# A change to a kernel

A Trainium2 kernel in raw Bass. Each change is traced through the code before it is run; then its result is given, and at the end why.

## The inputs

From the reference program:

~~~python
D_MODEL = 1024
BATCH = 1
SEQ = 512
DEPTH = 1
CHUNK = 64
Q_BLOCK = 128
HEAD_DIM = 64
N_HEADS_SPARSE = 8
N_HEADS_SB = 8
W_SPARSE = N_HEADS_SPARSE * HEAD_DIM
W_SB = N_HEADS_SB * HEAD_DIM
N_IDX_HEADS = 8
IDX_DIM = 64
INDEX_TOPK = 256
N_BUCKETS = 32
MAX_DISTANCE = 128
D_FF = -(-8 * D_MODEL // (3 * 256)) * 256
RMS_EPS = 1e-6
IN_SIZES = (W_SPARSE, W_SPARSE, W_SPARSE,
            N_IDX_HEADS * IDX_DIM, IDX_DIM, N_IDX_HEADS,
            W_SB, W_SB, W_SB,
            D_MODEL, D_MODEL)
IN_WIDTH = sum(IN_SIZES)
kernel_name = 'hybrid_dsa_stickbreaking_block'
_drawn_inputs = setup_inputs
def setup_inputs(seed: int = 0) -> dict:
    key = jax.random.key(seed)
    ks = jax.random.split(key, 16)
    f32 = jnp.float32
    def w(k, shape, fan_in):
        return jax.random.normal(k, shape, f32) * fan_in ** -0.5
    def gain(k):
        return 1.0 + 0.05 * jax.random.normal(k, (DEPTH, D_MODEL), f32)
    return {
        'x': jax.random.normal(ks[0], (BATCH, SEQ, D_MODEL), f32),
        'w_in': w(ks[1], (DEPTH, D_MODEL, IN_WIDTH), D_MODEL),
        'w_branch_sparse': w(ks[2], (DEPTH, W_SPARSE, D_MODEL), W_SPARSE),
        'w_branch_sb': w(ks[3], (DEPTH, W_SB, D_MODEL), W_SB),
        'w_out': w(ks[4], (DEPTH, D_MODEL, D_MODEL), D_MODEL),
        'w_gate_up': w(ks[5], (DEPTH, D_MODEL, 2 * D_FF), D_MODEL),
        'w_down': w(ks[6], (DEPTH, D_FF, D_MODEL), D_FF),
        'g_pre_mix': gain(ks[7]),
        'g_post_mix': gain(ks[8]),
        'g_pre_ffn': gain(ks[9]),
        'g_post_ffn': gain(ks[10]),
        'rel_bias': 0.5 * jax.random.normal(ks[11], (N_BUCKETS, N_HEADS_SPARSE), f32),
    }
def setup_inputs(seed=0):
    import zlib
    import numpy as np
    out = dict(_drawn_inputs(seed))
    spreads = {}
    factors = {}
    for name, (base, spread) in spreads.items():
        noise = np.random.default_rng([zlib.crc32(name.encode()), seed]).standard_normal(out[name].shape)
        drawn = base * np.exp(spread * noise) if base else spread * noise
        out[name] = __import__('jax').numpy.asarray(drawn.astype(out[name].dtype))
    for name, factor in factors.items():
        out[name] = (out[name] * factor).astype(out[name].dtype)
    return out
~~~

## The kernel

This version passes the check below. Parts that the changes do not touch are left out, as marked.

~~~python
import math
from contextlib import ExitStack
import numpy as np
import concourse.bass as bass
from concourse import mybir
F32 = mybir.dt.float32
F32R = mybir.dt.float32r
ACT = mybir.ActivationFunctionType
ALU = mybir.AluOpType
P = 128
D, S = 1024, 512
KC = D // P
TB = S // P
HD = 64
HEADS = 8
PAIRS = HEADS // 2
# ... lines 17 to 20 left out
EPS = 1e-6
BUCKETS, MAX_DISTANCE = 32, 128
W = HEADS * HD
COL_QA, COL_KA, COL_VA, COL_QI = 0, W, 2 * W, 3 * W
COL_KI = 4 * W
COL_QB = COL_KI + HD + HEADS
COL_KB, COL_VB = COL_QB + W, COL_QB + 2 * W
# ... lines 28 to 35 stand in the diff
T_GA = T_QKA + 2 * PAIRS
T_GB = T_GA + KC
T_BR = T_GB + KC
T_OUT = T_BR + KC
T_UP = T_OUT + KC
T_DOWN = T_UP + 2 * FC
T_END = T_DOWN + FC
PACK = {4: 0, 3: 512, 1: 896, 2: 1024}
TRI = 1280
ALL = 2 * HEADS
FILL = T_BR - T_FILL
GATES = T_GA - T_FILL
READ = PAIRS + 2
LAST = 4
REPLACED = -3.4e38
OUTSIDE = -3.0e38
MASKED = -1.0e30
FIRST_FILL = 16
STEPS = (5, 8, 1)
ROUNDS = TOPK // 8
FIRST_ROUNDS = 11
def fill_range(i, part):
    first = FIRST_FILL + i * sum(STEPS) + sum(STEPS[:part])
# ... lines 59 to 61 left out
def t5_bucket(rel):
    half = BUCKETS // 2
# ... lines 64 to 69 left out
def bias_runs():
    runs = []
    for e in range(383):
        b = t5_bucket(e - 255)
        if runs and runs[-1][0] == b:
            runs[-1][2] = e + 1
        else:
# ... lines 77 to 83 stand in the diff
        return ctx.enter_context(nc.semaphore(name))
    top = [0]
    def sb(name, cols, dt=F32, rows=P):
        shape = [rows] + (list(cols) if isinstance(cols, (list, tuple)) else [cols])
        t = nc.alloc_sbuf_tensor_at(name, shape, dt, offset=base + top[0])
        top[0] += -(-int(np.prod(shape[1:])) * 4 // 32) * 32
        return t
    base = -(-nc.sbuf_base // 512) * 512
    h_hi, h_lo = sb("h_hi", [KC, S], F32R), sb("h_lo", [KC, S], F32R)
    raw = sb("raw", [4, 1024])
    w_hi, w_lo = sb("w_hi", [2, 1024], F32R), sb("w_lo", [2, 1024], F32R)
    ident = sb("ident", P)
    big_ident = sb("big_ident", P, F32R)
    neg_tri = sb("neg_tri", [2, P], F32R)
    rel_in_rows = sb("rel_in_rows", HEADS, rows=BUCKETS)
    sumsq, var, std, rstd = (sb(n, 4 * TB) for n in ("sumsq", "var", "std", "rstd"))
    max8 = sb("max8", [3, 8])
    w_tok = sb("w_tok", [TB, HEADS])
    row_max, neg_max, p_sum, p_inv = (sb(n, [2, TB]) for n in ("row_max", "neg_max", "p_sum", "p_inv"))
    rel_t = sb("rel_t", BUCKETS, rows=HEADS)
    rel_far = sb("rel_far", 1, rows=HEADS)
    top[0] = zone1 = -(-top[0] // 512) * 512
# ... lines 106 to 110 left out
    zone2 = top[0]
    e_buf = sb("e_buf", [2, TRI])
    a_hi, a_lo = sb("a_hi", TRI, F32R), sb("a_lo", TRI, F32R)
    q_twice, k_both = sb("q_twice", [2, S], F32R), sb("k_both", [2, S], F32R)
    q_lo = sb("q_lo", [2, S], F32R)
    v_both = sb("v_both", [2, TB, P], F32R)
    att_rest, att_out = sb("att_rest", S, rows=HD), sb("att_out", S)
    bias_mask = sb("bias_mask", TRI)
    toeplitz = sb("toeplitz", [2, 2 * P])
# ... lines 120 to 139 stand in the diff
    ends = sb("ends", TRI)
    top[0] = zone1
    wo_hi, wo_lo = sb("wo_hi", [LAST, D], F32R), sb("wo_lo", [LAST, D], F32R)
    wu_hi, wu_lo = sb("wu_hi", [2, D], F32R), sb("wu_lo", [2, D], F32R)
    top[0] = zone1
    wd_hi, wd_lo = sb("wd_hi", [LAST, D], F32R), sb("wd_lo", [LAST, D], F32R)
    top[0] = zone1
# ... lines 147 to 152 left out
    top[0] = zone2
    m_hi, m_lo = sb("m_hi", [KC, S], F32R), sb("m_lo", [KC, S], F32R)
    x1 = sb("x1", [TB, D])
    end = max(end, top[0])
    ps = ctx.enter_context(nc.psum_tensor("ps", [P, 8, 512], F32))
    flat = ps[:, :, :].rearrange("p b n -> p (b n)")
    def bank(b, cols=512):
        return ps[:, b, 0:cols]
    Z = [2 * 512, 5 * 512]
    def fill_slot(k):
        return (w3_hi, w3_lo, 0) if k % 3 == 2 else (w_hi, w_lo, k % 3)
    def z(s, a, b):
        return flat[:, Z[s] + a:Z[s] + b]
    f_dram = nc.dram_tensor("f_dram", (HEADS, 384), F32, kind="Internal").ap()
# ... lines 167 to 174 stand in the diff
    acc_free = sem("acc_free")
    squared, var_done, root_done, inverse_done = (
        sems(*(f"{n}{k}" for k in range(4))) for n in ("squared", "var_done", "root_done", "inverse_done"))
    x_normed, block_turned, h_hi_done, h_lo_done = sems("x_normed", "block_turned", "h_hi_done", "h_lo_done")
# ... lines 179 to 186 stand in the diff
    v_done, va_kept, vb_kept = sems("v_done", "va_kept", "vb_kept")
    qk_hi_done, q_lo_done, k_lo_done = sems("qk_hi_done", "q_lo_done", "k_lo_done")
    v_hi_done, v_lo_done, scores_done = sems("v_hi_done", "v_lo_done", "scores_done")
    out_done, o_hi_done, o_lo_done = sems("out_done", "o_hi_done", "o_lo_done")
    att_rest_done, att_out_done = sems("att_rest_done", "att_out_done")
    ends_done, keep_done, beta_done, scan_done = sems("ends_done", "keep_done", "beta_done", "scan_done")
    a_hi_done, a_lo_done = sems("a_hi_done", "a_lo_done")
    bias_mask_done, logits_done, neg_max_done, exp_done = sems("bias_mask_done", "logits_done", "neg_max_done", "exp_done")
    p_inv_done, probs_done, probs_turned = sems("p_inv_done", "probs_done", "probs_turned")
    sigmoid_done, gated, mixed, summed = sems("sigmoid_done", "gated", "mixed", "summed")
    m_hi_done, m_lo_done = sems("m_hi_done", "m_lo_done")
    silu_done, act_done, d_hi_done, d_lo_done = sems("silu_done", "act_done", "d_hi_done", "d_lo_done")
    out_rows = out[0].rearrange("(t p) d -> p t d", p=P)
    x_rows = x[0].rearrange("(t p) d -> p t d", p=P)
    win = w_in[0].rearrange("(c p) n -> p c n", p=P)
    wup = w_gate_up[0].rearrange("(c p) n -> p c n", p=P)
    wbr = [w_branch_sparse[0].rearrange("(c p) n -> p c n", p=P),
           w_branch_sb[0].rearrange("(c p) n -> p c n", p=P)]
    block = ctx.enter_context(nc.Block())
    def at(i, n=1):
# ... lines 207 to 216 stand in the diff
            if not isinstance(d, int) or d >= 1:
                sp.wait_ge(raw_in, d * 32)
            if first:
                first(d, j)
            for u in range(2):
                dst, s = src(raw[:, at((d % 2) * 2 + u), :], j, u)
                sp.dma_start(dst, s).then_inc(raw_in, 16)
        def cols(w, first, step_j, step_u):
            def src(dst, j, u):
                return dst.rearrange("p o (c n) -> p (o c) n", c=KC), w[:, :, at(first + j * step_j + u * step_u, P)]
            return src
# ... lines 228 to 241 stand in the diff
            d2 = dst.rearrange("p o (s n) -> p (o s) n", s=2)
            rows = w_in[0][at((2 * j + u) * P, P), :]
            return d2, rows[:, COL_VA:COL_VA + 2 * (COL_VB - COL_VA)].rearrange(
                "p (s n) -> p s n", s=2)[:, :, 0:W]
        loop(T_V, KC // 2, v_rows)
        sp.wait_ge(f_out, 1)
        sp.dma_start(f_dram, f_bias[:, :]).then_inc(f_out, 16)
        pair(T_FILL // 2, 1, heads_b)
        sp.wait_ge(f_out, 17)
        sp.dma_start(f_copies, f_dram.unsqueeze(1).to_broadcast([HEADS, P, 384])).then_inc(f_out, 16)
        def toeplitz_rows(j):
            if j >= 2:
                sp.wait_ge(bias_mask_done, j - 1)
# ... lines 255 to 258 left out
        sp.wait_ge(f_out, 33)
# ... lines 260 to 282 left out
        def rows(w):
# ... lines 284 to 300 left out
        for t in range(TB - 1):
            sp.wait_ge(y_done[t // 2], t % 2 + 1)
            sp.dma_start(out_rows[:, t, :], x1[:, t, :]).then_inc(stored, 16)
        for n in range(2):
            sp.wait_ge(y_done[n], 3 - n)
            half = slice(n * 512, (n + 1) * 512)
            sp.dma_start(out_rows[:, TB - 1, half], x1[:, TB - 1, half]).then_inc(stored, 16)
        sp.wait_ge(stored, 16 * (TB + 1))
    @block.tensor
    def _(pe):
        mm = nc.tensor.matmul
        def weights(t):
            pe.wait_ge(w_hi_done, t + 1)
            pe.wait_ge(w_lo_done, t + 1)
        def chunk_mms(acc, slot, c, first, last, a_hi_, a_lo_, hi=w_hi, lo=w_lo):
# ... lines 316 to 320 left out
        def proj_part(acc, slot, c0, c1, hi=w_hi, lo=w_lo):
            for c in range(c0, c1):
                ins = chunk_mms(acc, slot, c, c == 0, c == KC - 1, h_hi[:, c, :], h_lo[:, c, :], hi, lo)
            return ins
        def proj_blocks(i, t0, t1):
            hi, lo = (w_hi, w_lo) if i < 2 else (wu_hi, wu_lo)
            for c in range(KC):
# ... lines 328 to 338 stand in the diff
                    ins = mm(bank(2 * t + n), a[:, t * P:(t + 1) * P], w[:, slot, n * 512:(n + 1) * 512],
                             start=first and p == 0, stop=last and p == 2)
            return ins
        def token_tile(slot, act_hi_, act_lo_, first, last, order=range(TB), before=None, signal=None):
            for i, t in enumerate(order):
# ... lines 344 to 349 left out
        def block_by_block(end, hi, lo, acts, ready, before=None, lead=LAST):
            steps = [(t, i) for part in ((0, lead), (lead, LAST)) for t in range(2) for i in range(*part)]
            for t, i in steps + [(t, i) for t in range(2, TB) for i in range(LAST)]:
# ... lines 353 to 355 left out
                if before:
                    before(t, i)
                ins = token_block(t, i, *acts[i], False, i == LAST - 1, hi, lo)
                if t == TB - 1:
                    ins.then_inc(tile_done, 1)
# ... lines 361 to 367 stand in the diff
            ins.then_inc(block_turned, 1)
# ... lines 369 to 432 stand in the diff
        pe.wait_ge(idx_relu, HEADS)
        for c in range(KC):
            weights(T_V + c)
            ins = token_tile(c % 2, h_hi[:, c, :], h_lo[:, c, :], c == 0, c == KC - 1,
                             order=(1, 2, 3, 0) if c == 0 else range(TB), before=v_banks if c == 0 else None,
                             signal=v_done if c == KC - 1 else None)
            ins.then_inc(tile_done, 1)
        def fill(first, end):
            for s in range(first, end):
                k, c = s // KC, s % KC
                if c == 0:
# ... lines 444 to 446 left out
                    else:
                        pe.wait_ge(acc_free, READ + k - 1)
                hi, lo, slot = fill_slot(k)
                ins = proj_part(bank(k % 2), slot, c, c + 1, hi, lo)
                if c == KC - 1:
                    ins.then_inc(tile_done, 1)
# ... lines 453 to 559 left out
        def down(c, u, first, order=range(TB), before=None):
# ... lines 561 to 576 left out
    def _(sc):
        run = nc.scalar.activation
        def split(d, u):
            sc.wait_ge(raw_in, d * 32 + 32)
            if not isinstance(d, int) or d >= 1:
                sc.wait_ge(tile_done, d * 2 + (u - 1))
            run(w_hi[:, at(u), :], raw[:, at((d % 2) * 2 + u), :], ACT.Copy).then_inc(w_hi_done, 1)
# ... lines 584 to 586 left out
        def split_qk(i):
            g, h = i // 2, i % 2
            r = slice(HD * h, HD * h + HD)
            sc.wait_ge(acc_free, 2 * g + (PAIRS + 2))
            if i >= 2:
                sc.wait_ge(scores_done, i - 1)
            run(q_twice[r, h, :], proj[r, 2 * g, :], ACT.Copy).then_inc(qk_hi_done, 1)
            run(k_both[r, h, :], proj[r, 2 * g + 1, :], ACT.Copy).then_inc(qk_hi_done, 1)
            o = slice(HD - HD * h, P - HD * h)
            run(q_twice[o, h, :], proj[r, 2 * g, :], ACT.Copy).then_inc(qk_hi_done, 1)
        def split_v(g):
# ... lines 598 to 601 left out
            first = (g * P + W) % (2 * W)
            run(v_both[:, :, :, 0:HD], v_tok[:, :, first:first + P].rearrange("p t (h d) -> p h t d", h=2),
                ACT.Copy).then_inc(v_hi_done, 1)
        def square(k, t, src, dst):
            run(dst, src, ACT.Square, accum_out=sumsq[:, k * TB + t:k * TB + t + 1]).then_inc(squared[k], 1)
        def root(k, t):
            i = slice(k * TB + t, k * TB + t + 1)
            sc.wait_ge(var_done[k], t + 1)
            run(std[:, i], var[:, i], ACT.Sqrt).then_inc(root_done[k], 1)
# ... lines 611 to 652 stand in the diff
        for h in range(HEADS):
            s = h % 2
            sc.wait_ge(idx_scores, h + 1)
            if h >= 2:
# ... lines 657 to 663 stand in the diff
        for c in range(KC - 1):
            split((T_V + c + 2) // 2, c % 2)
        for t in range(TB):
            if t == TB - 1:
                split(T_FILL // 2, 1)
            sc.wait_ge(*((v_done, t + 1) if t < TB - 1 else (tile_done, T_V + KC)))
            run(v_tok[:, t, 0:W], bank(2 * t), ACT.Copy).then_inc(va_kept, 1)
            run(v_tok[:, t, W:2 * W], bank(2 * t + 1), ACT.Copy).then_inc(vb_kept, 1)
        split_v(0)
        nc.scalar.preload_act_table(ACT.Sigmoid)
        def split_fill(k):
            hi, _, slot = fill_slot(k)
            sc.wait_ge(raw_in, (T_FILL + k) // 2 * 32 + 32)
            sc.wait_ge(tile_done, T_FILL + k - 2)
            run(hi[:, slot, :], raw[:, (T_FILL + k) % 4, :], ACT.Copy).then_inc(w_hi_done, 1)
        def tile_end(k):
            sc.wait_ge(tile_done, T_FILL + k + 1)
            slot = k + 2 if k < GATES else k - GATES
# ... lines 682 to 687 left out
            run(proj[:, slot, :], bank(k % 2), ACT.Copy,
                scale=HD ** -0.5 if k < GATES and k % 2 == 0 else 1.0).then_inc(acc_free, 1)
# ... lines 690 to 813 left out
        for u in range(2):
            sc.wait_ge(tile_done, T_UP + u + 1)
            run(w_hi[:, u, :], raw[:, (T_UP + u) % 4, :], ACT.Copy).then_inc(w_hi_done, 1)
            if u == 0:
                run(silu[:, 0, :], bank(0), ACT.Silu).then_inc(silu_done, 1)
        sc.wait_ge(tile_done, T_UP + 3)
        run(silu[:, 1, :], bank(2), ACT.Silu).then_inc(silu_done, 1)
# ... lines 821 to 830 left out
        for i in range(LAST):
            c = FC - LAST + i
            sc.wait_ge(raw_in, (T_DOWN + c) // 2 * 32 + 32)
            run(wd_hi[:, i, :], raw[:, (T_DOWN + c) % 4, :], ACT.Copy).then_inc(w_hi_done, 1)
            run(h_hi[:, i, :], act[:, c, :], ACT.Copy).then_inc(d_hi_done, 1)
        nc.scalar.preload_act_table(ACT.Sqrt)
        for t in range(TB):
            square_sum(3, t, T_END, TB - 1)
            root(3, t)
# ... lines 840 to 855 stand in the diff
        def split_qk(i, tiles):
            g, h = i // 2, i % 2
            r = slice(HD * h, HD * h + HD)
            gp.wait_ge(w_lo_done, tiles)
            gp.wait_ge(q_lo_done, i + 2)
            gp.wait_ge(qk_hi_done, 3 * i + 1)
            nc.gpsimd.tensor_tensor(q_lo[r, h, :], proj[r, 2 * g, :], q_twice[r, h, :], sub).then_inc(q_lo_done, 1)
            gp.wait_ge(q_lo_done, i + 3)
        def split_v(g):
            gp.wait_ge(v_hi_done, g + 1)
            first = (g * P + W) % (2 * W)
            nc.gpsimd.tensor_tensor(v_both[:, :, :, HD:P], v_tok[:, :, first:first + P].rearrange("p t (h d) -> p h t d", h=2),
                                    v_both[:, :, :, 0:HD], sub).then_inc(v_lo_done, 1)
        def rest_out(i):
            r, chunk = slice(HD * (i % 2), HD * (i % 2) + HD), (i // 2 + PAIRS) % KC
            gp.wait_ge(o_hi_done, i + 1)
            nc.gpsimd.tensor_tensor(o_lo[r, chunk, :], att_out[r, :], o_hi[r, chunk, :], sub).then_inc(o_lo_done, 1)
            gp.wait_ge(o_lo_done, i + 1)
        def bias_and_mask(j):
            gp.wait_ge(toep_in[j % 2], j // 2 * 16 + 16)
            if j:
                gp.wait_ge(logits_done, j)
            else:
                gp.wait_ge(mask_done, 1)
            for b in (3, 2, 0, 1):
                a, near = PACK[b + 1], max(b - 1, 0) * P
                end_ = (b + 1) * P
                skip = 2 * P - (end_ - near)
# ... lines 884 to 899 stand in the diff
        ins.then_inc(f_out, 1)
        for u in range(2):
            split(T_V // 2, u)
        gp.wait_ge(qk_hi_done, 1)
        gp.wait_ge(w_lo_done, T_V + 2)
        for h in range(2):
            if h:
                gp.wait_ge(q_lo_done, h)
            nc.gpsimd.memset(q_lo[HD - HD * h:P - HD * h, h, :].bitcast(F32), 0.0).then_inc(q_lo_done, 1)
        gp.wait_ge(q_lo_done, 2)
# ... lines 910 to 914 left out
        def split_fill(k):
            hi, lo, slot = fill_slot(k)
            gp.wait_ge(w_hi_done, T_FILL + k + 1)
            nc.gpsimd.tensor_tensor(lo[:, slot, :], raw[:, (T_FILL + k) % 4, :], hi[:, slot, :], sub).then_inc(w_lo_done, 1)
# ... lines 919 to 927 left out
        for i in range(ALL):
            first, end = fill_range(i, 0)
# ... lines 930 to 962 left out
        gp.wait_ge(d_lo_done, 4 * LAST)
        for i in range(LAST):
            t = T_END - LAST + i
            gp.wait_ge(w_hi_done, t + 1)
            nc.gpsimd.tensor_tensor(wd_lo[:, i, :], raw[:, t % 4, :], wd_hi[:, i, :], sub).then_inc(w_lo_done, 1)
        for t, cols in ((0, D), (1, D), (TB - 1, 512)):
            gp.wait_ge(y_normed, TB + t + 1)
            nc.gpsimd.tensor_tensor(x1[:, t, 0:cols], x1[:, t, 0:cols], y_buf[:, t, 0:cols], ALU.add).then_inc(y_done[0], 1)
    @block.vector
    def _(ve):
        stt, tt, ts = nc.vector.scalar_tensor_tensor, nc.vector.tensor_tensor, nc.vector.tensor_scalar
        sub = ALU.subtract
        def variance(k, t):
            i = slice(k * TB + t, k * TB + t + 1)
            ve.wait_ge(squared[k], t + 1)
            ts(var[:, i], sumsq[:, i], 1.0 / D, EPS, ALU.mult, ALU.add).then_inc(var_done[k], 1)
        def inverse(k, t):
            i = slice(k * TB + t, k * TB + t + 1)
            ve.wait_ge(root_done[k], t + 1)
            nc.vector.reciprocal(rstd[:, i], std[:, i]).then_inc(inverse_done[k], 1)
            ve.wait_ge(inverse_done[k], t + 1)
        def scale_rows(k, t, dst, src, gain):
# ... lines 985 to 1032 stand in the diff
            for b in (3, 2, 1):
                a, n = PACK[b + 1], (b + 1) * P
                src, w = relu_buf[:, h % 2, a:a + n], w_tok[:, b, h:h + 1]
                if h == 0:
                    ins = ts(score[:, a:a + n], src, w, None, ALU.mult)
                else:
# ... lines 1039 to 1042 left out
        def k_rest(i):
# ... lines 1044 to 1046 left out
            tt(k_both[o, h, :], proj[r, 2 * g + 1, :], k_both[r, h, :], sub).then_inc(k_lo_done, 1)
# ... lines 1048 to 1052 left out
        for b in range(TB):
            last = PACK[b + 1] + (b + 1) * P - 1
# ... lines 1055 to 1220 left out
        for i in range(LAST):
            c = FC - LAST + i
            ve.wait_ge(d_hi_done, c + 1)
            tt(h_lo[:, i, :], act[:, c, :], h_hi[:, i, :], sub).then_inc(d_lo_done, 1)
# ... lines 1225 to 1232 left out
        for n in range(2):
            half = slice(n * 512, (n + 1) * 512)
            stt(y_buf[:, t, half], bank(2 * t + n), rstd[:, i:i + 1], g_out_row[:, half], ALU.mult, ALU.mult).then_inc(y_normed, 1)
        ve.wait_ge(y_normed, 2 * TB + 1)
        half = slice(512, D)
        tt(x1[:, t, half], x1[:, t, half], y_buf[:, t, half], ALU.add).then_inc(y_done[1], 1)
    ctx.close()
_INS = ["x", "w_in", "w_branch_sparse", "w_branch_sb", "w_out", "w_gate_up", "w_down",
        "g_pre_mix", "g_post_mix", "g_pre_ffn", "g_post_ffn", "rel_bias"]
def kernel(**inputs):
    import concourse.bacc as bacc
# ... lines 1244 to 1249 stand in the diff
        args.append(nc.dram_tensor(f"in_{name}", a.shape, mybir.dt.from_np(a.dtype), kind="ExternalInput").ap())
    args.append(nc.dram_tensor("out", (1, S, D), F32, kind="ExternalOutput").ap())
    build(nc, *args)
    return run_bass_kernel_spmd(nc, [arrays], core_ids=[0]).results[0]["out"]
~~~

## The check

Each version is built for the chip and then run in the instruction-level simulator with its race detector on. The run must end, and the outputs must be finite and agree with the reference within bounds. A version can fail by a data race, a semaphore race, a deadlock, NaN or inf, wrong values, a read of memory that it has not written, or a refusal by the build. The simulator fills memory that was never written with NaN and refuses most reads of bytes that still belong to an earlier tile. The race detector takes semaphore waits and drains, with what follows from them, as order. Queue order serves between TensorE's matmuls and transposes, except in the row-tile case below; on another engine it does not order a compute instruction's write after an earlier compute instruction's read, whatever the distance. It also counts as data races, when nothing orders them, two engines on one PSUM bank and 32-partition quadrant, reads included; two matmuls from different row tiles of one tiling mode into one bank and quadrant; and two Pool instructions in which different Q7 cores both read or both write the same 16 partitions, the cores being counted from each operand's start partition. A wait on an engine's compute instruction covers its earlier compute instructions. Most reads of SBUF or PSUM bytes last written under another tensor's name are refused, padding included.

## Change 1, to the kernel above

~~~diff
--- before.py
+++ after.py
@@ -28,8 +28,13 @@
 COL_GA = COL_QB + 3 * W
 COL_GB = COL_GA + D
 KW = HD + HEADS
-T_QI = 0
-T_QKB = T_QI + PAIRS
+QI_FIRST = 3
+WQ = QI_FIRST * P + KW
+XW = S + WQ
+FIRST = XW + 4
+WARM = 14
+T_QI3 = 1
+T_QKB = T_QI3 + 1
 T_V = T_QKB + 2
 T_FILL = T_V + KC
 T_QKA = T_FILL + 6
@@ -77,7 +82,7 @@
             runs.append([b, e, e + 1])
     runs[-1][2] = 384
     return runs
-def build(nc, x, w_in, w_branch_sparse, w_branch_sb, w_out, w_gate_up, w_down,
+def build(nc, first, x, w_in, w_branch_sparse, w_branch_sb, w_out, w_gate_up, w_down,
           g_pre_mix, g_post_mix, g_pre_ffn, g_post_ffn, rel_bias, out):
     ctx = ExitStack()
     def sem(name):
@@ -120,20 +125,23 @@
     w3_hi, w3_lo = sb("w3_hi", [1, 1024], F32R), sb("w3_lo", [1, 1024], F32R)
     end = top[0]
     top[0] = zone2
-    x_in = sb("x_in", [TB, D])
+    sq = sb("sq", [2, S])
+    sq_sum = sb("sq_sum", S)
+    sum_hi, sum_lo = sb("sum_hi", S, F32R), sb("sum_lo", S, F32R)
+    rstd_all, ki_f, wi_t = sb("rstd_all", S), sb("ki_f", S), sb("wi_t", S)
     qi_twice, qi_lo = sb("qi_twice", [HEADS, S], F32R), sb("qi_lo", [HEADS, S], F32R)
     ki_both, ki_hi = sb("ki_both", S, F32R), sb("ki_hi", S, F32R)
     end = max(end, top[0])
-    top[0] = zone2
-    wi_t = sb("wi_t", S)
-    top[0] = zone1 + 4 * (16 * S + TB * 1024)
-    kw_raw = sb("kw_raw", [KC, KW])
-    kw_hi, kw_lo = sb("kw_hi", [KC, KW], F32R), sb("kw_lo", [KC, KW], F32R)
-    relu_buf = sb("relu_buf", [2, TRI])
-    x_square = sb("x_square", D)
-    g_in, one_row = sb("g_in", D, rows=1), sb("one_row", P, rows=1)
+    top[0] = zone1
+    xf = sb("xf", [KC, 1024])
+    var_all, std_all, w_scale = sb("var_all", S), sb("std_all", S), sb("w_scale", S)
+    ones = sb("ones", P, F32R)
     tri_f = sb("tri_f", [2, P])
     f_bias, zeros8 = sb("f_bias", 384, rows=HEADS), sb("zeros8", 384, rows=HEADS)
+    top[0] = zone1 + 4 * (16 * S + TB * 1024)
+    wq_hi, wq_lo = sb("wq_hi", [KC, S], F32R), sb("wq_lo", [KC, S], F32R)
+    top[0] = zone1 + 4 * (16 * S + TB * 1024)
+    relu_buf = sb("relu_buf", [2, TRI])
     top[0] = heads_out
     keep_buf = sb("keep_buf", TRI)
     top[0] = heads_out + 4 * KC * S
@@ -167,8 +175,16 @@
     f_copies = nc.dram_tensor("f_copies", (HEADS, P, 384), F32, kind="Internal").ap()
     def sems(*names):
         return [sem(n) for n in names]
-    x_in_got, x1_in = sems(*(f"x_in_got{t}" for t in range(TB))), sems(*(f"x1_in{t}" for t in range(TB)))
-    small_in, first_in, kw_in = sems("small_in", "first_in", "kw_in")
+    x1_in = sems(*(f"x1_in{t}" for t in range(TB)))
+    small_in, first_in = sems("small_in", "first_in")
+    xg_hi_done, xg_lo_done, wq_hi0_done, wq_hi_done, wq_lo_done = sems(
+        "xg_hi_done", "xg_lo_done", "wq_hi0_done", "wq_hi_done", "wq_lo_done")
+    chunk_done, x_squared, squares_added, sum_hi_done, sum_lo_done = sems(
+        "chunk_done", "x_squared", "squares_added", "sum_hi_done", "sum_lo_done")
+    sum_spread, var_spread, std_spread, rstd_spread = sems("sum_spread", "var_spread", "std_spread", "rstd_spread")
+    x_scaled, x_scaled_gp, xn_hi_done, xn_lo_done = sems("x_scaled", "x_scaled_gp", "xn_hi_done", "xn_lo_done")
+    scale_kept, scale_squared, ki_scaled, wi_kept, qi_lo_done = sems(
+        "scale_kept", "scale_squared", "ki_scaled", "wi_kept", "qi_lo_done")
     g_mix_in, g_ffn_in, g_out_in, wsb_in = sems("g_mix_in", "g_ffn_in", "g_out_in", "wsb_in")
     f_out, stored, toep_in = sem("f_out"), sem("stored"), sems("toep_in0", "toep_in1")
     raw_in, w_hi_done, w_lo_done, tile_done = sems("raw_in", "w_hi_done", "w_lo_done", "tile_done")
@@ -179,8 +195,8 @@
     block_done, y_normed, x1_done = sems("block_done", "y_normed", "x1_done")
     y_done = sems("y_done0", "y_done1")
     const, const_gp, const_ve, tri_in = sems("const", "const_gp", "const_ve", "tri_in")
-    small_turned, far_kept, small_kept, gain_spread = sems("small_turned", "far_kept", "small_kept", "gain_spread")
-    kw_hi_done, kw_lo_done, kw_done, wi_done, w_tok_done = sems("kw_hi_done", "kw_lo_done", "kw_done", "wi_done", "w_tok_done")
+    small_turned, far_kept, small_kept = sems("small_turned", "far_kept", "small_kept")
+    wi_done, w_tok_done = sems("wi_done", "w_tok_done")
     ki_hi_done, ki_halves_done, qi_hi_done, qi_lo_zeroed = sems("ki_hi_done", "ki_halves_done", "qi_hi_done", "qi_lo_zeroed")
     idx_scores, idx_relu, idx_summed = sems("idx_scores", "idx_relu", "idx_summed")
     round_max, round_replaced, mask_done, far_masked = sems("round_max", "round_replaced", "mask_done", "far_masked")
@@ -207,10 +223,9 @@
         return bass.ds(i, n)
     @block.sync
     def _(sp):
+        for c in range(KC):
+            sp.dma_start(xf[:, c, 0:FIRST], first[c, :, :]).then_inc(first_in, 16)
         sp.dma_start(rel_in_rows[:, :], rel_bias).then_inc(small_in, 16)
-        sp.dma_start(g_in[:, :], g_pre_mix).then_inc(small_in, 16)
-        for t in range(2):
-            sp.dma_start(x_in[:, t, :], x_rows[:, t, :]).then_inc(x_in_got[t], 16)
         def pair(d, j, src, first=None):
             if not isinstance(d, int) or d >= 2:
                 sp.wait_ge(w_lo_done, (d - 1) * 2)
@@ -228,14 +243,9 @@
         def loop(first_tile, n, src):
             with sp.Fori(0, n) as j:
                 pair(j + first_tile // 2, j, src)
-        first_pair = cols(win, COL_QI, 0, P)
-        sp.dma_start(*first_pair(raw[:, 0:1, :], 0, 0)).then_inc(first_in, 16)
-        for t in range(2, TB):
-            sp.dma_start(x_in[:, t, :], x_rows[:, t, :]).then_inc(x_in_got[t], 16)
         sp.sem_inc(raw_in, 16)
-        sp.dma_start(*first_pair(raw[:, 1:2, :], 0, 1)).then_inc(raw_in, 16)
-        sp.dma_start(kw_raw[:, :, :], win[:, :, COL_KI:COL_KI + KW]).then_inc(kw_in, 16)
-        pair(1, 1, cols(win, COL_QI, 2 * P, P))
+        sp.dma_start(raw[:, 1:2, :].rearrange("p o (c n) -> p (o c) n", c=KC),
+                     win[:, :, COL_QI + QI_FIRST * P:COL_QI + PAIRS * P]).then_inc(raw_in, 16)
         heads_b = cols(win, COL_QB, P, W)
         pair(T_QKB // 2, 0, heads_b)
         def v_rows(dst, j, u):
@@ -328,11 +338,6 @@
                 ins = chunk_mms(bank(i)[:, t0 * P:t1 * P], i % 2, c, c == 0, c == KC - 1,
                                 h_hi[:, c, t0 * P:t1 * P], h_lo[:, c, t0 * P:t1 * P], hi, lo)
             return ins
-        def proj_tile(t, e, slot, acc):
-            weights(t)
-            if not isinstance(e, int) or e >= 2:
-                pe.wait_ge(acc_free, e - 1)
-            proj_part(acc, slot, 0, KC).then_inc(tile_done, 1)
         def token_block(t, slot, act_hi_, act_lo_, first, last, hi=w_hi, lo=w_lo):
             for p, (a, w) in enumerate(((act_hi_, hi), (act_hi_, lo), (act_lo_, hi))):
                 for n in range(2):
@@ -361,7 +366,7 @@
                 elif i == LAST - 1:
                     ins.then_inc(block_done, 1)
         def turn(k, t, src):
-            pe.wait_ge(x_normed, k * TB + t + 1)
+            pe.wait_ge(x_normed, (k - 1) * TB + t + 1)
             for c in range(KC):
                 ins = nc.tensor.transpose(bank(2 * t + c // 4)[:, c % 4 * P:(c % 4 + 1) * P],
                                           src[:, t, c * P:(c + 1) * P], ident[:, :])
@@ -369,64 +374,73 @@
         def first_part(k, tile, u, t0, t1):
             if t0 == 0:
                 weights(tile + u)
-            pe.wait_ge(h_lo_done, k * TB + t1)
+            pe.wait_ge(h_lo_done, (k - 1) * TB + t1)
             ins = proj_blocks(u, t0, t1)
             if t1 == TB:
                 ins.then_inc(tile_done, 1)
+        pe.sem_inc(tile_done, 1)
         pe.wait_ge(const, 2)
-        pe.wait_ge(small_in, 32)
-        mm(ps[0:HEADS, 5, 0:BUCKETS], rel_in_rows[:, :], ident[0:BUCKETS, 0:BUCKETS],
+        for _ in range(WARM):
+            nc.tensor.transpose(bank(6)[:, 0:P], ident[:, :], ident[:, :])
+        first_accs = [(bank(j), j * P, (j + 1) * P) for j in range(QI_FIRST)] + [(ps[0:KW, 4, :], QI_FIRST * P, WQ)]
+        def first_pass(w, act, c, first, last):
+            for acc, a, b in first_accs:
+                ins = mm(acc, w[:, c, a:b], act[:, c, :], start=first, stop=last)
+            return ins
+        for c in range(KC):
+            pe.wait_ge(xg_hi_done, c + 1)
+            pe.wait_ge(*((wq_hi_done, c) if c else (wq_hi0_done, 1)))
+            first_pass(wq_hi, h_hi, c, c == 0, False)
+            if c == KC // 2:
+                pe.wait_ge(sum_lo_done, 1)
+                mm(bank(5), ones[:, :], sum_hi[:, :], start=True, stop=False)
+                mm(bank(5), ones[:, :], sum_lo[:, :], start=False, stop=True).then_inc(sum_spread, 1)
+            pe.wait_ge(xg_lo_done, c + 1)
+            first_pass(wq_hi, h_lo, c, False, False)
+            pe.wait_ge(wq_lo_done, c + 1)
+            first_pass(wq_lo, h_hi, c, False, c == KC - 1).then_inc(chunk_done, 1)
+        pe.wait_ge(small_in, 16)
+        mm(ps[0:HEADS, 6, 0:BUCKETS], rel_in_rows[:, :], ident[0:BUCKETS, 0:BUCKETS],
            start=True, stop=True).then_inc(small_turned, 1)
-        for n in range(2):
-            ins = mm(bank(6 + n), one_row[:, :], g_in[:, n * 512:(n + 1) * 512], start=True, stop=True)
-        ins.then_inc(gain_spread, 1)
-        pe.wait_ge(small_kept, 1)
-        for t in range(3):
-            turn(0, t, x_in)
-        first_part(0, T_QI, 0, 0, 2)
-        turn(0, 3, x_in)
-        first_part(0, T_QI, 1, 0, 2)
-        first_part(0, T_QI, 0, 2, 4)
-        first_part(0, T_QI, 1, 2, 4)
-        pe.wait_ge(kw_hi_done, 1)
-        pe.wait_ge(kw_lo_done, 1)
+        weights(T_QI3)
         for c in range(KC):
-            acc = ps[0:KW, 2, :]
-            mm(acc, kw_hi[:, c, :], h_hi[:, c, :], start=c == 0, stop=False)
-            mm(acc, kw_hi[:, c, :], h_lo[:, c, :], start=False, stop=False)
-            ins = mm(acc, kw_lo[:, c, :], h_hi[:, c, :], start=False, stop=c == KC - 1)
-        ins.then_inc(kw_done, 1)
-        proj_tile(T_QI + 2, 2, 0, bank(0))
-        pe.wait_ge(ki_hi_done, 2)
+            pe.wait_ge(xn_lo_done, c + 1)
+            ins = proj_part(bank(3), T_QI3 % 2, c, c + 1)
+        ins.then_inc(tile_done, 1)
+        pe.wait_ge(wi_kept, 1)
         for t in range(TB):
             ins = mm(ps[:, 7, t * HEADS:(t + 1) * HEADS], wi_t[HD:KW, t * P:(t + 1) * P],
                      ident[HD:KW, HD:KW], start=True, stop=True)
         ins.then_inc(wi_done, 1)
-        proj_tile(T_QI + 3, 3, 1, bank(1))
         def indexer_scores(h):
             j, s = h // 2, h % 2
             if h >= 2:
                 pe.wait_ge(idx_relu, h - 1)
-            if s == 0:
-                pe.wait_ge(acc_free, j + 1)
+            if h == 0:
+                pe.wait_ge(qi_lo_done, PAIRS)
+                pe.wait_ge(ki_halves_done, 3)
+                pe.wait_ge(w_tok_done, 1)
+                pe.wait_ge(small_kept, 1)
             for b in (3, 2, 1):
                 n, rows = (b + 1) * P, slice(b * P, (b + 1) * P)
                 dst = z(s, PACK[b + 1], PACK[b + 1] + n)
                 mm(dst, qi_twice[:, h, rows], ki_both[:, 0:n], start=True, stop=False)
                 ins = mm(dst, qi_lo[:, h, rows], ki_hi[:, 0:n], start=False, stop=True)
             ins.then_inc(idx_scores, 1)
-        pe.wait_ge(ki_halves_done, 3)
-        pe.wait_ge(w_tok_done, 1)
-        for u in range(2):
-            for half in range(2):
-                h = 4 * u + 2 * half
-                indexer_scores(h)
-                indexer_scores(h + 1)
-                if half == 0:
+        def heads_b_steps(first, end):
+            for s in range(first, end):
+                u, c = s // KC, s % KC
+                if c == 0:
                     weights(T_QKB + u)
-                    pe.wait_ge(acc_free, 3 + u)
-                ins = proj_part(bank(u), u, 4 * half, 4 * half + 4)
-            ins.then_inc(tile_done, 1)
+                    pe.wait_ge(qi_lo_done, u + 1)
+                ins = proj_part(bank(u), u, c, c + 1)
+                if c == KC - 1:
+                    ins.then_inc(tile_done, 1)
+        steps = (0, 6, 10, 14, 16)
+        for j in range(PAIRS):
+            heads_b_steps(steps[j], steps[j + 1])
+            indexer_scores(2 * j)
+            indexer_scores(2 * j + 1)
         def v_banks(i):
             if i == TB - 1:
                 pe.wait_ge(acc_free, PAIRS + 2)
@@ -611,42 +625,56 @@
         def block_banks(t):
             return flat[:, 2 * t * 512:(2 * t + 2) * 512].rearrange("p (c n) -> p c n", n=P)
         def round_turned(k, t):
-            sc.wait_ge(block_turned, k * TB + t + 1)
+            sc.wait_ge(block_turned, (k - 1) * TB + t + 1)
             run(h_hi[:, :, t * P:(t + 1) * P], block_banks(t), ACT.Copy).then_inc(h_hi_done, 1)
-        def square_x(t):
-            sc.wait_ge(x_in_got[t], 16)
-            if t:
-                sc.wait_ge(squared[0], t)
-            square(0, t, x_in[:, t, :], x_square[:, :])
+        def round_x(c):
+            sc.wait_ge(first_in, 16 * c + 16)
+            run(h_hi[:, c, :], xf[:, c, 0:S], ACT.Copy, scale=xf[:, c, XW:XW + 1]).then_inc(xg_hi_done, 1)
+        def round_wq(c):
+            run(wq_hi[:, c, 0:WQ], xf[:, c, S:XW], ACT.Copy).then_inc(wq_hi_done, 1)
+        def square_x(c):
+            sc.wait_ge(first_in, 16 * c + 16)
+            if c >= 2:
+                sc.wait_ge(squares_added, max(1, c - 2))
+            run(sq[:, c % 2, :], xf[:, c, 0:S], ACT.Square).then_inc(x_squared, 1)
+        def round_scaled(c):
+            sc.wait_ge(*((x_scaled_gp, c // 2 + 1) if c % 2 else (x_scaled, c // 2 + 1)))
+            sc.wait_ge(chunk_done, c + 1)
+            run(h_hi[:, c, :], xf[:, c, 0:S], ACT.Copy, scale=xf[:, c, XW:XW + 1]).then_inc(xn_hi_done, 1)
         nc.scalar.preload_act_table(ACT.Sqrt)
-        square_x(0)
-        root(0, 0)
-        square_x(1)
-        sc.wait_ge(first_in, 16)
-        run(w_hi[:, 0, :], raw[:, 0, :], ACT.Copy).then_inc(w_hi_done, 1)
-        root(0, 1)
-        square_x(2)
-        root(0, 2)
-        round_turned(0, 0)
-        square_x(3)
-        round_turned(0, 1)
-        root(0, 3)
-        split(0, 1)
-        round_turned(0, 2)
-        round_turned(0, 3)
-        sc.wait_ge(kw_in, 16)
-        run(kw_hi[:, :, :], kw_raw[:, :, :], ACT.Copy).then_inc(kw_hi_done, 1)
+        sc.sem_inc(w_hi_done, 1)
+        sc.sem_inc(acc_free, PAIRS)
+        round_x(0)
+        for c in range(1, KC // 2 + 1):
+            round_x(c)
+            round_wq(c)
+            square_x(2 * c - 2)
+            square_x(2 * c - 1)
+        sc.wait_ge(squares_added, KC - 1)
+        run(sum_hi[:, :], sq_sum[:, :], ACT.Copy).then_inc(sum_hi_done, 1)
+        for c in range(KC // 2 + 1, KC):
+            round_x(c)
+            round_wq(c)
+        sc.wait_ge(var_spread, 1)
+        run(std_all[:, :], var_all[:, :], ACT.Sqrt).then_inc(std_spread, 1)
+        split(T_QI3 // 2, T_QI3 % 2)
+        for c in range(KC):
+            round_scaled(c)
+            if c == 4:
+                split(T_QKB // 2, 0)
         for t in range(PAIRS):
-            if t == 2:
-                sc.wait_ge(kw_done, 1)
-                run(ki_hi[0:HD, :], ps[0:HD, 2, :], ACT.Copy).then_inc(ki_hi_done, 1)
-                run(wi_t[HD:KW, :], ps[HD:KW, 2, :], ACT.Copy, scale=float(HEADS) ** -0.5).then_inc(ki_hi_done, 1)
-            split((t + 2) // 2, t % 2)
-            sc.wait_ge(tile_done, t + 1)
+            if t == 1:
+                sc.wait_ge(ki_scaled, 1)
+                run(ki_hi[0:HD, :], ki_f[0:HD, :], ACT.Copy).then_inc(ki_hi_done, 1)
+            if t < QI_FIRST:
+                sc.wait_ge(chunk_done, KC)
+            else:
+                split(T_QKB // 2, 1)
+                sc.wait_ge(tile_done, T_QI3 + 1)
             for h in range(2):
                 r, o = slice(HD * h, HD * h + HD), slice(HD - HD * h, P - HD * h)
-                run(qi_twice[r, 2 * t + h, :], ps[r, t % 2, :], ACT.Copy).then_inc(qi_hi_done, 1)
-                run(qi_twice[o, 2 * t + h, :], ps[r, t % 2, :], ACT.Copy).then_inc(qi_hi_done, 1)
+                run(qi_twice[r, 2 * t + h, :], ps[r, t, :], ACT.Copy).then_inc(qi_hi_done, 1)
+                run(qi_twice[o, 2 * t + h, :], ps[r, t, :], ACT.Copy).then_inc(qi_hi_done, 1)
         def keep_sb(j, u, first):
             split(first // 2 + 1, u)
             read_out(first + u, u, j * 2 + u, HD ** -0.5 if u == 0 else 1.0)
@@ -657,7 +685,7 @@
                 sc.wait_ge(idx_summed, h - 1)
             run(relu_buf[:, s, 0:PACK[1]], z(s, 0, PACK[1]), ACT.Relu, scale=HD ** -0.5)
             run(relu_buf[:, s, PACK[2]:TRI], z(s, PACK[2], TRI), ACT.Relu, scale=HD ** -0.5).then_inc(idx_relu, 1)
-            if h % 4 == 3:
+            if h % 4 == 1:
                 keep_sb(0, h // 4, T_QKB)
         split_qk(0)
         split_qk(1)
@@ -840,16 +868,11 @@
     @block.gpsimd
     def _(gp):
         sub = ALU.subtract
-        nc.gpsimd.memset(one_row[:, :], 1.0).then_inc(const, 1)
+        nc.gpsimd.memset(ones[:, :].bitcast(F32), 1.0).then_inc(const, 1)
         nc.gpsimd.memset(ident[:, :], 0.0).then_inc(const_gp, 1)
         gp.wait_ge(const_gp, 1)
         nc.gpsimd.affine_select(ident[:, :], ident[:, :], pattern=[[-1, P]], base=0, channel_multiplier=1,
                                 compare_op=ALU.not_equal, fill=1.0).then_inc(const, 1)
-        nc.gpsimd.memset(zeros8[:, :], 0.0).then_inc(const_gp, 1)
-        nc.gpsimd.memset(tri_f[:, :, :], -1.0).then_inc(const_gp, 1)
-        gp.wait_ge(const_gp, 3)
-        nc.gpsimd.affine_select(tri_f[:, :, :], tri_f[:, :, :], pattern=[[0, 2], [1, P]], base=0, channel_multiplier=-1,
-                                compare_op=ALU.is_ge, fill=0.0).then_inc(tri_in, 1)
         def split(d, u):
             gp.wait_ge(w_hi_done, d * 2 + (u + 1))
             nc.gpsimd.tensor_tensor(w_lo[:, at(u), :], raw[:, at((d % 2) * 2 + u), :], w_hi[:, at(u), :], sub).then_inc(w_lo_done, 1)
@@ -884,16 +907,37 @@
                 ins = nc.gpsimd.tensor_tensor(bias_mask[:, a + near:a + end_], score[:, a + near:a + end_],
                                               toeplitz[:, j % 2, skip:2 * P], ALU.add)
             ins.then_inc(bias_mask_done, 1)
+        def rest_wq(c):
+            gp.wait_ge(*((wq_hi_done, c) if c else (wq_hi0_done, 1)))
+            nc.gpsimd.tensor_tensor(wq_lo[:, c, 0:WQ], xf[:, c, S:XW], wq_hi[:, c, 0:WQ], sub).then_inc(wq_lo_done, 1)
+        def scale_x(c):
+            gp.wait_ge(xg_lo_done, c + 1)
+            nc.gpsimd.tensor_tensor(xf[:, c, 0:S], xf[:, c, 0:S], rstd_all[:, :], ALU.mult).then_inc(x_scaled_gp, 1)
+        gp.sem_inc(w_lo_done, 1)
+        for c in range(KC):
+            rest_wq(c)
+            if c == 3:
+                gp.wait_ge(wq_lo_done, c + 1)
+                for h in range(2):
+                    if h:
+                        gp.wait_ge(qi_lo_zeroed, h)
+                    nc.gpsimd.memset(qi_lo[HD - HD * h:P - HD * h, h::2, :].bitcast(F32), 0.0).then_inc(qi_lo_zeroed, 1)
+                gp.wait_ge(qi_lo_zeroed, 2)
+        gp.wait_ge(rstd_spread, 1)
+        for c in (1, 3, 5):
+            scale_x(c)
+            if c == 3:
+                split(T_QI3 // 2, T_QI3 % 2)
+        scale_x(7)
+        split(T_QKB // 2, 0)
+        gp.wait_ge(w_lo_done, T_QKB + 1)
+        nc.gpsimd.memset(zeros8[:, :], 0.0).then_inc(const_gp, 1)
+        nc.gpsimd.memset(tri_f[:, :, :], -1.0).then_inc(const_gp, 1)
+        gp.wait_ge(const_gp, 3)
+        nc.gpsimd.affine_select(tri_f[:, :, :], tri_f[:, :, :], pattern=[[0, 2], [1, P]], base=0, channel_multiplier=-1,
+                                compare_op=ALU.is_ge, fill=0.0).then_inc(tri_in, 1)
         gp.wait_ge(tri_in, 1)
-        for h in range(2):
-            if h:
-                gp.wait_ge(qi_lo_zeroed, h)
-            nc.gpsimd.memset(qi_lo[HD - HD * h:P - HD * h, h::2, :].bitcast(F32), 0.0).then_inc(qi_lo_zeroed, 1)
-        gp.wait_ge(qi_lo_zeroed, 2)
-        split(0, 0)
-        split(0, 1)
-        for t in range(PAIRS):
-            split((t + 2) // 2, t % 2)
+        split(T_QKB // 2, 1)
         gp.wait_ge(small_kept, 1)
         for b, first, last in bias_runs():
             ins = nc.gpsimd.tensor_scalar(f_bias[:, first:last], zeros8[:, first:last], rel_t[:, b:b + 1], None, ALU.add)
@@ -985,48 +1029,83 @@
             inverse(k, t)
             stt(dst, src, rstd[:, k * TB + t:k * TB + t + 1], gain, ALU.mult, ALU.mult).then_inc(x_normed, 1)
         def rest_turned(k, t):
-            ve.wait_ge(h_hi_done, k * TB + t + 1)
+            ve.wait_ge(h_hi_done, (k - 1) * TB + t + 1)
             tt(h_lo[:, :, t * P:(t + 1) * P], flat[:, 2 * t * 512:(2 * t + 2) * 512].rearrange("p (c n) -> p c n", n=P),
                h_hi[:, :, t * P:(t + 1) * P], sub).then_inc(h_lo_done, 1)
         ve.sem_inc(act_done, 2)
+        def rest_x(c):
+            ve.wait_ge(xg_hi_done, c + 1)
+            stt(h_lo[:, c, :], xf[:, c, 0:S], xf[:, c, XW:XW + 1], h_hi[:, c, :], ALU.mult, sub).then_inc(xg_lo_done, 1)
+        def add_squares(c):
+            ve.wait_ge(x_squared, c + 1)
+            if c == 1:
+                tt(sq_sum[:, :], sq[:, 0, :], sq[:, 1, :], ALU.add).then_inc(squares_added, 1)
+            else:
+                ve.wait_ge(squares_added, c - 1)
+                tt(sq_sum[:, :], sq_sum[:, :], sq[:, c % 2, :], ALU.add).then_inc(squares_added, 1)
+        def scale_x(c):
+            ve.wait_ge(xg_lo_done, c + 1)
+            tt(xf[:, c, 0:S], xf[:, c, 0:S], rstd_all[:, :], ALU.mult).then_inc(x_scaled, 1)
+        def rest_scaled(c):
+            ve.wait_ge(xn_hi_done, c + 1)
+            stt(h_lo[:, c, :], xf[:, c, 0:S], xf[:, c, XW:XW + 1], h_hi[:, c, :], ALU.mult, sub).then_inc(xn_lo_done, 1)
+        ve.wait_ge(first_in, 16)
+        nc.vector.tensor_copy(wq_hi[:, 0, 0:WQ], xf[:, 0, S:XW]).then_inc(wq_hi0_done, 1)
+        rest_x(0)
+        for c in range(1, KC // 2 + 1):
+            rest_x(c)
+            if c > 1:
+                add_squares(2 * c - 2)
+            add_squares(2 * c - 1)
+        ve.wait_ge(sum_hi_done, 1)
+        tt(sum_lo[:, :], sq_sum[:, :], sum_hi[:, :], sub).then_inc(sum_lo_done, 1)
+        rest_x(KC // 2 + 1)
+        ve.wait_ge(sum_spread, 1)
+        ts(var_all[:, :], bank(5), 1.0 / D, EPS, ALU.mult, ALU.add).then_inc(var_spread, 1)
+        for c in range(KC // 2 + 2, KC):
+            rest_x(c)
+        ve.wait_ge(std_spread, 1)
+        nc.vector.reciprocal(rstd_all[:, :], std_all[:, :]).then_inc(rstd_spread, 1)
+        ve.wait_ge(rstd_spread, 1)
+        for c in range(0, KC, 2):
+            scale_x(c)
+            if c >= 2:
+                rest_scaled(c - 2)
+                rest_scaled(c - 1)
+        nc.vector.tensor_copy(w_scale[HD:KW, :], rstd_all[HD:KW, :]).then_inc(scale_kept, 1)
+        ve.wait_ge(scale_kept, 1)
+        plain = HD + 2 * QI_FIRST
+        tt(w_scale[HD:plain, :], rstd_all[HD:plain, :], rstd_all[HD:plain, :], ALU.mult).then_inc(scale_squared, 1)
+        rest_scaled(KC - 2)
+        rest_scaled(KC - 1)
+        ve.wait_ge(chunk_done, KC)
+        tt(ki_f[0:HD, :], ps[0:HD, 4, :], rstd_all[0:HD, :], ALU.mult).then_inc(ki_scaled, 1)
+        ve.wait_ge(scale_squared, 1)
+        stt(wi_t[HD:KW, :], ps[HD:KW, 4, :], float(HEADS) ** -0.5, w_scale[HD:KW, :], ALU.mult, ALU.mult).then_inc(wi_kept, 1)
         ve.wait_ge(small_turned, 1)
         far = t5_bucket(-MAX_DISTANCE - 1)
-        nc.vector.tensor_copy(rel_far[:, :], ps[0:HEADS, 5, far:far + 1]).then_inc(far_kept, 1)
+        nc.vector.tensor_copy(rel_far[:, :], ps[0:HEADS, 6, far:far + 1]).then_inc(far_kept, 1)
         ve.wait_ge(far_kept, 1)
-        ts(rel_t[:, :], ps[0:HEADS, 5, 0:BUCKETS], rel_far[:, 0:1], None, sub).then_inc(small_kept, 1)
-        for t in range(TB):
-            variance(0, t)
-            if t == 0:
-                ve.wait_ge(gain_spread, 1)
-            if t == 3:
-                rest_turned(0, 1)
-            scale_rows(0, t, x_in[:, t, :], x_in[:, t, :], flat[:, 6 * 512:8 * 512])
-            if t == 2:
-                rest_turned(0, 0)
-        rest_turned(0, 2)
-        rest_turned(0, 3)
-        ve.wait_ge(kw_hi_done, 1)
-        tt(kw_lo[:, :, :], kw_raw[:, :, :], kw_hi[:, :, :], sub).then_inc(kw_lo_done, 1)
-        ve.wait_ge(tri_in, 1)
-        nc.vector.tensor_copy(neg_tri[:, :, :], tri_f[:, :, :]).then_inc(const_ve, 1)
-        ve.wait_ge(const, 1)
-        ts(big_ident[:, :], ident[:, :], -MASKED, None, ALU.mult).then_inc(const_ve, 1)
+        ts(rel_t[:, :], ps[0:HEADS, 6, 0:BUCKETS], rel_far[:, 0:1], None, sub).then_inc(small_kept, 1)
         for t in range(PAIRS):
-            if t == 2:
-                ve.wait_ge(ki_hi_done, 2)
-                tt(ki_both[HD:P, :], ps[0:HD, 2, :], ki_hi[0:HD, :], sub).then_inc(ki_halves_done, 1)
+            if t == 1:
+                ve.wait_ge(ki_hi_done, 1)
+                tt(ki_both[HD:P, :], ki_f[0:HD, :], ki_hi[0:HD, :], sub).then_inc(ki_halves_done, 1)
                 nc.vector.tensor_copy(ki_both[0:HD, :], ki_hi[0:HD, :]).then_inc(ki_halves_done, 1)
                 nc.vector.tensor_copy(ki_hi[HD:P, :], ki_hi[0:HD, :]).then_inc(ki_halves_done, 1)
             ve.wait_ge(qi_hi_done, 4 * t + 4)
             ve.wait_ge(qi_lo_zeroed, 2)
             for h in range(2):
                 r = slice(HD * h, HD * h + HD)
-                ins = tt(qi_lo[r, 2 * t + h, :], ps[r, t % 2, :], qi_twice[r, 2 * t + h, :], sub)
-            ins.then_inc(acc_free, 1)
-            if t == 2:
-                ve.wait_ge(wi_done, 1)
-                nc.vector.tensor_copy(w_tok[:, :, :].rearrange("p t h -> p (t h)"),
-                                      ps[:, 7, 0:TB * HEADS]).then_inc(w_tok_done, 1)
+                ins = tt(qi_lo[r, 2 * t + h, :], ps[r, t, :], qi_twice[r, 2 * t + h, :], sub)
+            ins.then_inc(qi_lo_done, 1)
+        ve.wait_ge(wi_done, 1)
+        nc.vector.tensor_copy(w_tok[:, :, :].rearrange("p t h -> p (t h)"),
+                              ps[:, 7, 0:TB * HEADS]).then_inc(w_tok_done, 1)
+        ve.wait_ge(tri_in, 1)
+        nc.vector.tensor_copy(neg_tri[:, :, :], tri_f[:, :, :]).then_inc(const_ve, 1)
+        ve.wait_ge(const, 2)
+        ts(big_ident[:, :], ident[:, :], -MASKED, None, ALU.mult).then_inc(const_ve, 1)
         ve.wait_ge(w_tok_done, 1)
         for h in range(HEADS):
             ve.wait_ge(idx_relu, h + 1)
@@ -1244,6 +1323,11 @@
     from concourse.bass_utils import run_bass_kernel_spmd
     nc = bacc.Bacc("TRN2", target_bir_lowering=False, num_devices=1)
     arrays, args = {}, []
+    w, d = inputs["w_in"][0], KC * P
+    laid = np.concatenate([inputs["x"][0].T, w[:, COL_QI:COL_QI + QI_FIRST * P], w[:, COL_KI:COL_KI + KW],
+                           inputs["g_pre_mix"][0][:, None], np.zeros((d, FIRST - XW - 1), np.float32)], axis=1)
+    arrays["in_first"] = np.ascontiguousarray(laid.reshape(KC, P, FIRST))
+    args.append(nc.dram_tensor("in_first", (KC, P, FIRST), F32, kind="ExternalInput").ap())
     for name in _INS:
         a = np.ascontiguousarray(inputs[name])
         arrays[f"in_{name}"] = a
~~~

### Trace

1. Hunks, in order.
- Constants: `T_QI3 = 1`, so T_QKB = 2, T_V = 4, T_FILL = 12. WQ = 3·128 + 72 = 456, XW = 968, FIRST = 972.
- `build` gains the DRAM operand `first`.
- Buffers: `x_in` becomes `sq`, `sq_sum`, `sum_hi/lo`, `rstd_all`, `ki_f`, `wi_t`. At zone1 come `xf`, `var_all`, `std_all`, `w_scale`, `ones`, `tri_f`, `f_bias`, `zeros8`. At zone1 + 48 KiB come `wq_hi/lo`, with `relu_buf` over them.
- Semaphores: `x_in_got*` and `kw_*` go; `chunk_done`, `xg_*`, `xn_*` and others come.
- SP: eight DMAs on `first_in`; `raw_in` is topped up with `sem_inc`.
- TensorE: a chunk-wise first pass into banks 0, 1, 2 and 4, the sum in bank 5, QI tile 3 in bank 3, and `heads_b_steps`.
- ScalarE, Pool and VectorE: rounding, squaring and rescaling by chunk.
- Host: builds `in_first`.

2. Host layout. 512 + 384 + 72 + 1 + 3 zero columns = 972 = FIRST, reshaped to (8, 128, 972). `xf[:, c, 0:FIRST]` is [128, 972], and column 968 is the gain. Shapes agree.

3. The eight input DMAs: `for c in range(KC): sp.dma_start(xf[:, c, 0:FIRST], first[c, :, :]).then_inc(first_in, 16)`. SP issues all eight with no wait between them. Consumers are `sc.wait_ge(first_in, 16 * c + 16)` in `round_x` and `square_x`, and `ve.wait_ge(first_in, 16)` before the copy into `wq_hi[:, 0, ...]`. Is `first_in >= 16` proof that chunk 0 has landed?

Every increment goes to one semaphore, with up to 8·16 = 128 outstanding. The Trainium skill's DMA page says each DMA runs on up to 16 engines that finish independently, each posting +1, and that with two DMAs in flight on one semaphore a wait for 16·(k+1) can pass before DMA k has fully landed. Example: 15 increments from chunk 0 and one from chunk 1 reach 16 while one engine's share of chunk 0 is missing. The same holds for 32 and 64; only 128 is sound, since it is the whole count.

Does a line serialise the issues? The loop has none. Elsewhere, `pair` has `sp.wait_ge(raw_in, d * 32)` before each new pair and consumers ask for the full pair. The removed code gave each x block its own `x_in_got[t]`. Thus the intermediate waits, 16 to 112, can be met by different increments: a semaphore race, with a possible read of unlanded `xf` behind it. Nothing closes it.

4. The first pass. For c = 0 TensorE waits `xg_hi_done` 1 and `wq_hi0_done` 1; for c = 4, 5 and 4; for c = 7, 8 and 7. `round_wq` starts at c = 1, so `wq_hi_done` reaches 7. Pool posts `wq_lo_done` 8. Groups occupy banks 0, 1, 2 and 4, one group each, so `start` in one does not clear another. Bank 5 is separate, and its sum waits `sum_lo_done`.

5. Could the squares deadlock? `square_x(2)` waits `squares_added` 1, supplied by `add_squares(1)` after `x_squared` 2. `square_x(4)` waits 2 and `square_x(7)` waits 5. Slot c % 2 is then already consumed. The last count is 7 = KC − 1, which ScalarE awaits. TensorE at c = 4 needs `sum_lo_done`; ScalarE reaches `sum_hi` after round_x(4) without needing TensorE. No cycle.

6. Overwriting xf, h_hi and h_lo. VectorE and Pool scale a chunk after `xg_lo_done`, which covers round_x and rest_x. The squares' reads are covered by VectorE's `x_squared` waits before `rstd_spread`. `round_scaled` waits `chunk_done` c + 1 before replacing h_hi; h_lo follows through `xn_hi_done`. Ordered.

7. Tile counts. TensorE's `sem_inc` makes `tile_done` 1, QI tile 3 makes 2, and the T_QKB tiles make 3 and 4. `split(1, 0)` waits for 1, `split(1, 1)` for 2. keep_sb at h = 1 calls `split(2, 0)`, which waits for 3, reached in steps 6 to 10 before `indexer_scores(2)`. At h = 5 it waits for 4, reached in steps 14 to 16 before scores 6. `raw_in` reaches 32 from `sem_inc` 16 plus one DMA. These counts meet.

8. PSUM reuse. Scores use banks 2–4 and 5–7. `qi_lo_done` 4, `ki_halves_done` 3, `w_tok_done` and `small_kept` cover readers of banks 2, 3, 4, 7 and 6. Bank 5's reader precedes these on VectorE, which the later waits cover. Banks 0 and 1 wait `qi_lo_done` u + 1. Closed.

9. New SBUF overlays. `f_bias` now starts at 32 KiB + 6 KiB + 0.5 KiB + 1 KiB = 39.5 KiB past zone1. If `v_tok` follows a 32 KiB `proj` there, ScalarE writes `v_tok[:, 1]` and `[:, 2]` over `f_bias`, which SP's `sp.dma_start(f_dram, f_bias[:, :])` reads; the wait `f_out` 17 stands only on SP, after `pair(T_FILL // 2, ...)`. ScalarE's `raw_in` 224 wait proves that pair landed; whether it covers this earlier DMA too is left open here. The allocations in lines 106–110 are left out, so this stays a possible second fault.

10. Operand legality. `ki_f` and `wi_t` each take one PSUM input with an SBUF one. `sum_hi`, `wq_hi` and `ones` are F32R in SBUF. Pool touches SBUF only. No objection arises.

11. Weighing. The `first_in` waits come first in the program, and the shared increments are ambiguous on every schedule, because no issue waits for the previous DMA. The `f_bias` overlay would come much later and depends on unseen lines. The forecast is a semaphore race at the first `first_in` wait, on ScalarE or VectorE.

Verdict before the run: it fails with a semaphore race (chance of passing: 8 in 100).

### Result

The version failed with a semaphore race.

~~~text
SemaphoreRace: DVE (I-4895) waits for semaphore $105 first_in >= 16, which can be met by SP (I-132) (incremented it to 16) and also by SP (I-139) (incremented it to 128): on hardware the wait may pass after either.
~~~

## Trying a fix

Step 3 found it: DVE's `first_in >= 16` guards chunk 0, yet SP's eight DMAs share $105 up to 128. Each chunk needs its own semaphore. Step 9's likely overlay is mended too: `f_bias` returns to its former offset, outside the presumed `v_tok`.

~~~diff
--- before.py
+++ after.py
@@ -138,9 +138,11 @@
     ones = sb("ones", P, F32R)
     tri_f = sb("tri_f", [2, P])
-    f_bias, zeros8 = sb("f_bias", 384, rows=HEADS), sb("zeros8", 384, rows=HEADS)
+    zeros8 = sb("zeros8", 384, rows=HEADS)
     top[0] = zone1 + 4 * (16 * S + TB * 1024)
     wq_hi, wq_lo = sb("wq_hi", [KC, S], F32R), sb("wq_lo", [KC, S], F32R)
     top[0] = zone1 + 4 * (16 * S + TB * 1024)
     relu_buf = sb("relu_buf", [2, TRI])
+    top[0] = zone1 + 4 * (16 * S + TB * 1024 + 6720)
+    f_bias = sb("f_bias", 384, rows=HEADS)
     top[0] = heads_out
     keep_buf = sb("keep_buf", TRI)
@@ -177,5 +179,6 @@
         return [sem(n) for n in names]
     x1_in = sems(*(f"x1_in{t}" for t in range(TB)))
-    small_in, first_in = sems("small_in", "first_in")
+    small_in = sem("small_in")
+    first_in = sems(*(f"first_in{c}" for c in range(KC)))
     xg_hi_done, xg_lo_done, wq_hi0_done, wq_hi_done, wq_lo_done = sems(
         "xg_hi_done", "xg_lo_done", "wq_hi0_done", "wq_hi_done", "wq_lo_done")
@@ -225,5 +228,5 @@
     def _(sp):
         for c in range(KC):
-            sp.dma_start(xf[:, c, 0:FIRST], first[c, :, :]).then_inc(first_in, 16)
+            sp.dma_start(xf[:, c, 0:FIRST], first[c, :, :]).then_inc(first_in[c], 16)
         sp.dma_start(rel_in_rows[:, :], rel_bias).then_inc(small_in, 16)
         def pair(d, j, src, first=None):
@@ -629,10 +632,10 @@
             run(h_hi[:, :, t * P:(t + 1) * P], block_banks(t), ACT.Copy).then_inc(h_hi_done, 1)
         def round_x(c):
-            sc.wait_ge(first_in, 16 * c + 16)
+            sc.wait_ge(first_in[c], 16)
             run(h_hi[:, c, :], xf[:, c, 0:S], ACT.Copy, scale=xf[:, c, XW:XW + 1]).then_inc(xg_hi_done, 1)
         def round_wq(c):
             run(wq_hi[:, c, 0:WQ], xf[:, c, S:XW], ACT.Copy).then_inc(wq_hi_done, 1)
         def square_x(c):
-            sc.wait_ge(first_in, 16 * c + 16)
+            sc.wait_ge(first_in[c], 16)
             if c >= 2:
                 sc.wait_ge(squares_added, max(1, c - 2))
@@ -1050,5 +1053,5 @@
             ve.wait_ge(xn_hi_done, c + 1)
             stt(h_lo[:, c, :], xf[:, c, 0:S], xf[:, c, XW:XW + 1], h_hi[:, c, :], ALU.mult, sub).then_inc(xn_lo_done, 1)
-        ve.wait_ge(first_in, 16)
+        ve.wait_ge(first_in[0], 16)
         nc.vector.tensor_copy(wq_hi[:, 0, 0:WQ], xf[:, 0, S:XW]).then_inc(wq_hi0_done, 1)
         rest_x(0)
~~~

Each `first_in[c]` reaches 16 only by its own DMA, so every wait names one transfer. Seven more semaphores should fit among the 256 on the core, of which some are reserved. `f_bias` now overlays chunk 5 of `wq_lo`, whose TensorE reads precede `small_turned` and hence `small_kept`, for which Pool waits before it writes `f_bias`. Its former offset keeps later users as they were. A slip in the unprinted lines, or wrong values that the race hid, remains the risk. Chance of passing: 82 in 100.

The patched version passed the check.

The run confirms that eight separate `first_in` semaphores satisfy the checker; the patched version was not run on a chip. This cures the fault: all eight copies may still be in flight together, and nothing of the change is given up but seven more semaphores. The `f_bias` move was not tested alone and rests on left-out allocations, so neither its need nor its benefit is proven. No other printed place calls for mending.

## Why change 1 failed

A wait on a shared count proves one copy only if no other copy's increments can fill it. The checker's message applies that rule, and for hardware the Trainium skill's DMA page gives it. In the earlier passing kernel `first_in` took a single copy and the x blocks used `x_in_got[t]`.

The fault is real on a chip: the same page reports stale reads from this pattern on trn2, gone once each in-flight buffer had its own semaphore.

The trace in hindsight. The forecast was right, and step 3 decided it: only the full total of the shared semaphore is sound.

Step 9's possible second fault was the `f_bias` copy against `v_tok`. It rested on left-out allocations, and the patched version moves `f_bias` away, so its pass does not show whether the checker would have objected to the old placement.

That pass answers, for the checker only, the doubts closed in steps 4 to 8 and 10. The message settles the engine that step 11 left open: VectorE.

To carry over. When a change splits a load into several DMAs issued without waits on one semaphore, check every partial-count wait: only the full total proves a landing. A consumer that is to start before all the pieces have landed needs a count that no other piece can fill: give its piece a semaphore of its own, or let the later copies be issued only after a wait for the earlier one. A consumer that can wait for the full total may keep the shared semaphore.
